# A change to a kernel

A Trainium2 kernel in Tile. Each change is traced through the code before it is run; then its result is given, and at the end why.

## The inputs

From the reference program:

~~~python
D_MODEL = 1024
BATCH = 1
SEQ = 512
DEPTH = 1
CONV_WIDTH = 512
CONV_K = 31
HGRN_HEADS = 4
HGRN_DK = 128
HGRN_DV = 128
HGRN_KW = HGRN_HEADS * HGRN_DK
HGRN_VW = HGRN_HEADS * HGRN_DV
CHUNK = 64
MEM_LEN = 256
XA_HEADS = 4
XA_HEAD_DIM = D_MODEL // XA_HEADS
N_GROUPS = 4
EXPERTS_PER_GROUP = 8
N_EXPERTS = N_GROUPS * EXPERTS_PER_GROUP
TOP_K = 2
D_FF = 512
EPS = 1e-6
ROUTER_BIAS_SCALE = 0.01
_COLS = (CONV_WIDTH, CONV_WIDTH, HGRN_KW, HGRN_KW, HGRN_VW, HGRN_VW, D_MODEL, D_MODEL)
IN_COLS = sum(_COLS)
SPLITS = [sum(_COLS[:i]) for i in range(1, len(_COLS))]
kernel_name = 'hybrid_conv_hgrn2_xattn_hmoe_layer'
_drawn_inputs = setup_inputs
def setup_inputs(seed: int = 0) -> dict:
    key = jax.random.key(seed)
    ks = iter(jax.random.split(key, 32))
    def nrm(shape, fan_in):
        return jax.random.normal(next(ks), shape, jnp.float32) * (fan_in ** -0.5)
    def gain(shape):
        return 1.0 + 0.02 * jax.random.normal(next(ks), shape, jnp.float32)
    def small(shape, scale):
        return scale * jax.random.normal(next(ks), shape, jnp.float32)
    L = DEPTH
    return {
        'x': jax.random.normal(next(ks), (BATCH, SEQ, D_MODEL), jnp.float32),
        'mem': jax.random.normal(next(ks), (BATCH, MEM_LEN, D_MODEL), jnp.float32),
        'norm_mix_g': gain((L, D_MODEL)),
        'w_in': nrm((L, D_MODEL, IN_COLS), D_MODEL),
        'conv_w': nrm((L, CONV_K, CONV_WIDTH), CONV_K),
        'conv_b': small((L, CONV_WIDTH), 0.02),
        'conv_ln_g': gain((L, CONV_WIDTH)),
        'conv_ln_b': small((L, CONV_WIDTH), 0.02),
        'conv_w_out': nrm((L, CONV_WIDTH, D_MODEL), CONV_WIDTH),
        'hgrn_lb_logits': small((L + 1, HGRN_KW), 0.5),
        'hgrn_onorm_g': gain((L, HGRN_DV)),
        'hgrn_w_out': nrm((L, HGRN_VW, D_MODEL), HGRN_VW),
        'w_mix_out': nrm((L, D_MODEL, D_MODEL), D_MODEL),
        'norm_xa_g': gain((L, D_MODEL)),
        'norm_mem_g': gain((L, D_MODEL)),
        'xa_w_q': nrm((L, D_MODEL, D_MODEL), D_MODEL),
        'xa_w_k': nrm((L, D_MODEL, D_MODEL), D_MODEL),
        'xa_w_v': nrm((L, D_MODEL, D_MODEL), D_MODEL),
        'xa_w_o': nrm((L, D_MODEL, D_MODEL), D_MODEL),
        'norm_ffn_g': gain((L, D_MODEL)),
        'router_group_w': nrm((L, D_MODEL, N_GROUPS), D_MODEL),
        'router_group_b': small((L, N_GROUPS), ROUTER_BIAS_SCALE),
        'router_expert_w': nrm((L, D_MODEL, N_EXPERTS), D_MODEL),
        'router_expert_b': small((L, N_EXPERTS), ROUTER_BIAS_SCALE),
        'moe_w_gate': nrm((L, N_EXPERTS, D_MODEL, D_FF), D_MODEL),
        'moe_w_up': nrm((L, N_EXPERTS, D_MODEL, D_FF), D_MODEL),
        'moe_w_down': nrm((L, N_EXPERTS, D_FF, D_MODEL), D_FF),
        'final_norm_g': gain((D_MODEL,)),
    }
def setup_inputs(seed=0):
    import zlib
    import numpy as np
    out = dict(_drawn_inputs(seed))
    spreads = {}
    factors = {'norm_mix_g': 3.029,
     'conv_b': 2.827,
     'conv_ln_g': 12.345,
     'conv_ln_b': 14.28,
     'hgrn_onorm_g': 5.244,
     'norm_xa_g': 8.0,
     'norm_mem_g': 4.897,
     'router_group_b': 44.264,
     'router_expert_b': 38.504,
     'final_norm_g': 9.73,
     'norm_ffn_g': 8.0}
    for name, (base, spread) in spreads.items():
        noise = np.random.default_rng([zlib.crc32(name.encode()), seed]).standard_normal(out[name].shape)
        drawn = base * np.exp(spread * noise) if base else spread * noise
        out[name] = jnp.asarray(drawn.astype(out[name].dtype))
    for name, factor in factors.items():
        out[name] = (out[name] * factor).astype(out[name].dtype)
    return out
~~~

## The kernel

This version passes the check below. Parts that the changes do not touch are left out, as marked.

~~~python
from contextlib import ExitStack
import numpy as np
import concourse.bacc as bacc
import concourse.bass as bass
import concourse.tile as tile
from concourse import bass_utils, mybir
from concourse._compat import with_exitstack
from concourse.bass import ds
F32 = mybir.dt.float32
F32R = mybir.dt.float32r
BF16 = mybir.dt.bfloat16
I32 = mybir.dt.int32
U8 = mybir.dt.uint8
AF = mybir.ActivationFunctionType
OP = mybir.AluOpType
AX = mybir.AxisListType
PSUM = bass.MemoryType.PSUM
SP, ACT, DVE = mybir.EngineType.SP, mybir.EngineType.Activation, mybir.EngineType.DVE
EPS = 1e-6
BIG = 1e30
T = 512
D = 1024
NB = 4
# ... lines 24 to 53 left out
def pe_cost(out, kw):
    n = free_size(out)
    if kw.get("lhsT") is not None and kw["lhsT"].dtype == F32R:
        return 0.42 * n if n >= 256 else 213
    return 1.68 * n if kw.get("lhsT") is not None else 110
@with_exitstack
def tile_layer(ctx, tc, x, mem, norm_mix_g, w_in, conv_w, conv_b, conv_ln_g, conv_ln_b, conv_w_out,
# ... lines 61 to 63 left out
               out, dbg=None, upto=99):
# ... lines 65 to 67 left out
    V, S, G, PE = meters
    def dump(name, ap):
        if dbg and name in dbg:
            nc.sync.dma_start(out=dbg[name], in_=ap)
# ... lines 72 to 76 left out
    const = ctx.enter_context(tc.tile_pool(name="const", bufs=1))
    keep = ctx.enter_context(tc.tile_pool(name="keep", bufs=1))
    pool = ctx.enter_context(tc.tile_pool(name="pool", bufs=3))
    psum = ctx.enter_context(tc.tile_pool(name="psum", bufs=8, space=PSUM))
    ctx.enter_context(tc.manual_schedule())
    def unit(name, dt=F32):
        return pool.tile([128, 2048], dt, name=name, tag="u", bufs=16)
    def side(name):
        return pool.tile([128, 1024], F32, name=name, tag="x", bufs=2)
    def q4(name, dt=F32, tag="o"):
        return pool.tile([128, 1024], dt, name=name, tag=tag, bufs=4 if tag == "o" else 3)
    def bank(name):
        return psum.tile([128, 512], F32, name=name, tag="b")
    plan = []
    def plan_t(w, c0, ncols, nk):
        for c in range(c0, c0 + ncols, 256):
            for k in range(0, nk, 4):
                plan.append((w, k, 4, c, 256))
    def plan_n(w, c0, ncols):
        for c in range(c0, c0 + ncols, 512):
# ... lines 97 to 99 left out
    RAW, SPL, WIDE = 4, 3, 16
    extra = []
    def push_raw():
# ... lines 103 to 115 left out
        raw = pool.tile([128, 1024], F32, name="raw", tag="raw", bufs=2)
        nc.sync.dma_start(out=raw.rearrange("p (k c) -> p k c", k=nk),
                          in_=w[k * 128:(k + nk) * 128, c:c + n].rearrange("(k p) c -> p k c", p=128))
        raws.append(raw)
    def push_split(lo_eng=None):
# ... lines 121 to 125 left out
        raw = raws[i][:, i % 2 * 1024:][:, :1024] if i < WIDE else raws[i]
        S.copy(out=hi, in_=raw)
        (lo_eng or (V if i < WIDE and i % 2 else G)).tensor_tensor(out=lo, in0=raw, in1=hi.bitcast(F32), op=OP.subtract)
# ... lines 129 to 153 left out
    def step(t):
        try:
            t[1] = next(t[0]) or 0
# ... lines 157 to 160 left out
    def drain(t=None):
        while threads if t is None else t in threads:
# ... lines 163 to 171 left out
        PE.matmul(ps, lhsT=a[0], rhs=b[0], start=start, stop=False)
        PE.matmul(ps, lhsT=a[0], rhs=b[1], start=False, stop=False)
        PE.matmul(ps, lhsT=a[1], rhs=b[0], start=False, stop=stop)
    def gemm_t(ncols, nk, act, n, evac, parts=1, mid=None):
        for c in range(0, ncols, 256):
            pss = [bank("pt") for _ in range(2)]
# ... lines 178 to 203 left out
    def gemm_n(act, blocks, evac, stagger=False, mid=None):
        pss = [bank("pn") for _ in range(blocks)]
# ... lines 206 to 227 left out
    plan_t(xa_w_k, 0, D, 8)
    plan_n(xa_w_v, 0, D)
# ... lines 230 to 236 left out
    plan_t(w_in, 6 * 512, 2 * D, 8)
    plan_t(hgrn_w_out, 0, D, 4)
    plan_t(conv_w_out, 0, D, 4)
    plan_n(w_mix_out, 0, D)
    plan_t(xa_w_q, 0, D, 8)
    plan_n(xa_w_o, 0, D)
    xs = keep.tile([128, NB, D], F32, name="xs")
# ... lines 244 to 250 left out
    extra.append(lambda: nc.sync.dma_start(out=gmix, in_=norm_mix_g.to_broadcast([128, D])))
    for b in range(NB):
        extra.append(lambda b=b: nc.sync.dma_start(out=xs[:, b, :], in_=x[b * 128:(b + 1) * 128, :]))
    extra.append(lambda: done.add("x"))
    ca = q4("ca")
    cat = [0]
    def carve(n, dt=F32):
        a = ca[:, cat[0]:cat[0] + n]
        cat[0] += n
        assert cat[0] <= 1024
        return a
    tmp = unit("tmp")
    ones = tmp[:, 0:128]
    V.memset(ones, 1.0)
    rows, trows = tmp[:, 128:256], tmp[:, 256:384]
    G.memset(tmp[:, 128:384], 0.0)
    ident = const.tile([128, 128], F32, name="ident")
    G.affine_select(ident, ones, pattern=[[1, 128]], compare_op=OP.is_equal, fill=0.0, base=0,
                    channel_multiplier=-1)
    identr = const.tile([128, 128], F32R, name="identr")
    V.tensor_copy(out=identr, in_=ident)
    onesr = const.tile([128, 128], F32R, name="onesr")
    V.tensor_copy(out=onesr, in_=ones)
    st = const.tile([128, 96], F32, name="st")
    def rsqrt(ssq, y, t, n, iters=3):
        V.tensor_scalar(ssq, ssq, 1.0 / n, EPS, op0=OP.mult, op1=OP.add)
        V.tensor_scalar(y.bitcast(I32), ssq.bitcast(I32), 1, None, op0=OP.arith_shift_right)
        V.tensor_scalar(y.bitcast(I32), y.bitcast(I32), -1.0, float(0x5F3759DF), op0=OP.mult, op1=OP.add)
        for _ in range(iters):
# ... lines 280 to 285 stand in the diff
        hv, lv = ([t.rearrange("p (k t) -> p k t", k=4) for t in s] for s in (hi, lo))
        return hv, lv
    def taker(pair):
        return lambda k: (pair[0][k // 4][:, k % 4, :], pair[1][k // 4][:, k % 4, :])
    def transposed(src, k0, dst_h, dst_l):
        ps = bank("px")
        for k in range(4):
            PE.transpose(ps[:, k * 128:(k + 1) * 128], src[:, (k0 + k) * 128:(k0 + k + 1) * 128], ident)
        pv = ps.rearrange("p (k t) -> p k t", k=4)
        S.copy(out=dst_h, in_=pv)
        V.tensor_tensor(out=dst_l, in0=pv, in1=dst_h.bitcast(F32), op=OP.subtract)
    memT = [unit("memT", F32R).rearrange("p (k t) -> p k t", k=8) for _ in range(2)]
    gmem = tmp[:, 1152:1160]
    pg = bank("pg")
    PE.transpose(pg[:, :8], grow[:8, :128], ident[:8, :8])
    V.tensor_copy(out=gmem, in_=pg[:, :8])
    sq = [q4("sq") for _ in range(2)]
    S.activation(sq[0], memx[:, 0, :], AF.Square, accum_out=st[:, 64:65])
    push_split(V)
    for k in range(8):
        pk = bank("px")[:, :256]
        for b in range(2):
            PE.transpose(pk[:, b * 128:(b + 1) * 128], memx[:, b, k * 128:(k + 1) * 128], ident)
        S.activation(memT[0][:, k, :], pk, AF.Copy, scale=gmem[:, k:k + 1])
        V.scalar_tensor_tensor(memT[1][:, k, :], pk, gmem[:, k:k + 1], memT[0][:, k, :].bitcast(F32),
                               op0=OP.mult, op1=OP.subtract)
    S.activation(sq[1], memx[:, 1, :], AF.Square, accum_out=st[:, 65:66])
    rsqrt(st[:, 64:66], st[:, 66:68], st[:, 68:70], D)
    diag, rmem = (tmp[:, c:c + 256] for c in (1280, 1536))
    for b in range(2):
        V.tensor_scalar(diag[:, b * 128:(b + 1) * 128], ident, st[:, 66 + b:67 + b], None, op0=OP.mult)
    def act_m(k):
        return memT[0][:, k, :], memT[1][:, k, :]
    vec_at, at, small = {}, 0, []
    for name, ap, n in (("cb", conv_b[0], 4), ("lng", conv_ln_g[0], 4), ("lnb", conv_ln_b[0], 4),
                        ("lb0", hgrn_lb_logits[0], 4), ("lb1", hgrn_lb_logits[1], 4), ("on", hgrn_onorm_g[0], 1),
                        ("ffn", norm_ffn_g[0], 8)):
        small.append((rows[at:at + n, :], ap.rearrange("(r p) -> r p", p=128)))
        vec_at[name] = at
        at += n
    small.append((trows[:TAPS * 4, :], conv_w.rearrange("t (c p) -> (t c) p", p=128)))
    extra.append(lambda: [nc.sync.dma_start(out=a, in_=b) for a, b in small])
    vecs = carve(32)
    taps = carve(TAPS * 4)
    def vec(name, i, n=1):
        return vecs[:, vec_at[name] + i:vec_at[name] + i + n]
    hT = act_pair("h")
    act_h = taker(hT)
    fa = carve(12)
    hv = carve(8)
    masks = carve(256).bitcast(U8).rearrange("p (l t) -> p l t", l=8)
    reset = carve(256).bitcast(BF16)
# ... lines 338 to 344 stand in the diff
    br = const.tile([128, 36], F32, name="br")
    gfn = const.tile([128, 8], F32, name="gfn")
    Mb = const.tile([128, 4, 32], BF16, name="Mb")
    ids = const.tile([1, 32], I32, name="ids")
    PCo = const.tile([128, 4, 64], F32, name="PCo")
    tli = const.tile([1, 2 * NTL + 1], I32, name="tli")
    def prepare():
        yield from until("x")
        yield 20000
        for b in range(NB):
            sq = q4("sq")
            S.activation(sq, xs[:, b, :], AF.Square, accum_out=st[:, b:b + 1])
        rsqrt(st[:, 0:4], st[:, 4:8], st[:, 8:12], D)
        yield now() + 2500
        for b in range(NB):
            t = q4("xn")
            V.scalar_tensor_tensor(t, xs[:, b, :], st[:, 4 + b:5 + b], gmix, op0=OP.mult, op1=OP.mult)
            yield now()
            for k2 in range(2):
                sl = slice(b * 128, (b + 1) * 128)
                transposed(t, k2 * 4, hT[0][k2][:, :, sl], hT[1][k2][:, :, sl])
        yield
        pv = bank("pv")
        PE.transpose(pv[:, :128], rows, ident)
        PE.transpose(pv[:, 128:256], trows, ident)
        V.tensor_copy(out=vecs, in_=pv[:, :32])
        V.tensor_copy(out=taps, in_=pv[:, 128:128 + TAPS * 4])
        lbe = tmp[:, 384:400]
        V.tensor_tensor(out=lbe[:, 8:12], in0=vec("lb0", 0, 4), in1=vec("lb1", 0, 4), op=OP.max)
        V.tensor_tensor(out=lbe[:, 0:4], in0=vec("lb0", 0, 4), in1=lbe[:, 8:12], op=OP.subtract)
        V.tensor_tensor(out=lbe[:, 4:8], in0=vec("lb1", 0, 4), in1=lbe[:, 8:12], op=OP.subtract)
        S.activation(lbe[:, 0:8], lbe[:, 0:8], AF.Exp)
        V.tensor_tensor(out=lbe[:, 12:16], in0=lbe[:, 0:4], in1=lbe[:, 4:8], op=OP.add)
        V.reciprocal(lbe[:, 12:16], lbe[:, 12:16])
        V.scalar_tensor_tensor(fa[:, 0:4], lbe[:, 4:8], 0.5, lbe[:, 12:16], op0=OP.mult, op1=OP.mult)
        V.tensor_scalar(fa[:, 4:8], fa[:, 0:4], -1.0, None, op0=OP.mult)
        V.tensor_scalar(fa[:, 8:12], fa[:, 0:4], -1.0, 1.0, op0=OP.mult, op1=OP.add)
        V.tensor_scalar(hv[:, 0:4], vec("lng", 0, 4), 0.5, None, op0=OP.mult)
        V.tensor_scalar(hv[:, 4:8], vec("lnb", 0, 4), 0.5, None, op0=OP.mult)
        yield
        prow, pcol = tmp[:, 512:640].bitcast(I32), tmp[:, 640:768].bitcast(I32)
        G.iota(prow, pattern=[[1, 128]], base=0, channel_multiplier=0)
        G.iota(pcol, pattern=[[0, 128]], base=0, channel_multiplier=1)
        xr = tmp[:, 768:896].bitcast(I32)
        V.tensor_tensor(out=xr, in0=pcol, in1=prow, op=OP.bitwise_xor)
        V.tensor_tensor(out=trib, in0=prow, in1=pcol, op=OP.is_ge)
        caus, half = tmp[:, 896:1024], tmp[:, 1024:1152]
        V.tensor_tensor(out=caus, in0=prow, in1=pcol, op=OP.is_gt)
        yield
        for li, m in enumerate(LEVELS):
            V.scalar_tensor_tensor(half, xr, float(m), caus, op0=OP.is_ge, op1=OP.mult)
            V.scalar_tensor_tensor(masks[:, li, :], xr, float(2 * m), half, op0=OP.is_lt, op1=OP.mult)
        V.tensor_copy(out=masks[:, 7, :], in_=ident)
        V.memset(reset, 1.0)
        for b in range(NB):
            V.memset(reset[:, b * 128:b * 128 + 1], 0.0)
        yield
        nc.scalar.dma_start(out=wr[:, :, 0:4], in_=router_group_w[0].rearrange("(k p) e -> p k e", p=128))
        nc.scalar.dma_start(out=wr[:, :, 4:36], in_=router_expert_w[0].rearrange("(k p) e -> p k e", p=128))
        nc.scalar.dma_start(out=br[:, 0:4], in_=router_group_b.to_broadcast([128, 4]))
        nc.scalar.dma_start(out=br[:, 4:36], in_=router_expert_b.to_broadcast([128, 32]))
# ... lines 406 to 412 stand in the diff
    keyT = unit("keyT").rearrange("p (k t) -> p k t", k=8)
    valN = unit("valN").rearrange("p (b d) -> p b d", b=2)
    start_thread(prepare())
    def ev_key(i, ps):
        if i == 0:
            pr = bank("pr")
            PE.matmul(pr[:, :256], lhsT=ones, rhs=diag, start=True, stop=True)
            V.tensor_copy(out=rmem, in_=pr[:, :256])
        V.tensor_tensor(out=keyT[:, i, :], in0=ps, in1=rmem, op=OP.mult)
    def ev_val(b, ps):
        S.activation(valN[:, b, c * 512:(c + 1) * 512], ps, AF.Copy, scale=st[:, 66 + b:67 + b])
    gemm_t(D, 8, act_m, MEM, ev_key)
    for c in range(2):
        gemm_n(act_m, 2, ev_val)
    drain()
    def u4(name, dt=F32):
        return unit(name, dt).rearrange("p (c t) -> p c t", c=4)
    Vn2 = [side("Vn").rearrange("p (b v) -> p b v", b=2) for _ in range(2)]
    Vn = [Vn2[b // 2][:, b % 2, :] for b in range(NB)]
    gemm_n(act_h, NB, lambda b, ps: S.copy(out=Vn[b], in_=ps))
    cum, kT, qT = u4("cum"), u4("kT"), u4("qT")
    def ev_f(i, ps):
        S.activation(cum[:, i, :], ps, AF.Tanh, scale=0.5)
        V.tensor_scalar(kT[:, i, :], cum[:, i, :], fa[:, 4 + i:5 + i], fa[:, i:i + 1], op0=OP.mult, op1=OP.add)
        V.tensor_scalar(cum[:, i, :], cum[:, i, :], fa[:, i:i + 1], fa[:, 8 + i:9 + i], op0=OP.mult, op1=OP.add)
    gemm_t(512, 8, act_h, T, ev_f)
# ... lines 439 to 447 left out
    def hgrn_state():
# ... lines 449 to 451 left out
        for b in range(NB):
            po = bank("po")
            for h in range(NH):
                sl = slice(h * 128, (h + 1) * 128)
# ... lines 456 to 459 left out
            if b < NB - 1:
                pk = bank("pk")
# ... lines 462 to 466 left out
                pst = bank("pst")
                for h in range(NH):
                    sl = slice(h * 128, (h + 1) * 128)
# ... lines 470 to 478 left out
        ssq, y, t = st[:, 16:32], st[:, 32:48], st[:, 48:64]
        sq = q4("sq")
        for b in range(NB):
# ... lines 482 to 485 left out
        rsqrt(ssq, y, t, 4 * 128)
        V.tensor_scalar(y, y, 0.5, None, op0=OP.mult)
        yield
        for b in range(NB):
            ov = oN[:, b, :].rearrange("p (h v) -> p h v", h=4)
            V.tensor_tensor(out=ov, in0=ov, in1=y[:, b * 4:b * 4 + 4, None].to_broadcast([128, 4, 128]), op=OP.mult)
            yield now()
        yield from until("g")
        ohl.extend((u4("oh", F32R), u4("ol", F32R)))
        for h in range(NH):
            ps = bank("pot")
            for b in range(NB):
# ... lines 498 to 500 left out
            V.scalar_tensor_tensor(ohl[1][:, h, :], gT[:, h, :], 0.5, ohl[0][:, h, :].bitcast(F32),
                                   op0=OP.mult, op1=OP.subtract)
            yield
    def hgrn_scores():
# ... lines 505 to 511 left out
        G.memset(ST, 0.0)
        def scores(li, left, right, at):
            for b in range(NB):
                yield at
                ps = bank("psc")
# ... lines 517 to 519 left out
                V.copy_predicated(ST[:, b, :].rearrange("p (h t) -> p h t", h=4),
                                  masks[:, li:li + 1, :].to_broadcast([128, 4, 128]),
                                  ps.rearrange("p (h t) -> p h t", h=4))
        prev = None
        for li, m in enumerate(LEVELS):
            z = u4("z")
            zv, cv, qv, kv = (t.rearrange("p c (n two m) -> p (c n) two m", two=2, m=m) for t in (z, cum, qT, kT))
            mid = cv[:, :, 0, m - 1:m].to_broadcast([128, 1024 // m, m])
            V.tensor_tensor(out=zv[:, :, 0, :], in0=mid, in1=cv[:, :, 0, :], op=OP.subtract)
            V.tensor_tensor(out=zv[:, :, 1, :], in0=cv[:, :, 1, :], in1=mid, op=OP.subtract)
            S.activation(z, z, AF.Exp)
            yield
            if prev is None:
                yield from until("q")
            else:
                yield from scores(li - 1, prev, prev, at)
# ... lines 536 to 540 left out
        yield from scores(7, kT, qT, 0)
        qe, ke = u4("qe"), u4("ke")
        state["qe"], state["ke"] = qe, ke
        S.activation(qe, cum, AF.Exp)
        elast = const.tile([128, 16], F32, name="elast")
# ... lines 546 to 548 left out
        V.tensor_tensor(out=kevb, in0=cvb[:, :, 127:128].to_broadcast([128, 16, 128]), in1=cvb, op=OP.subtract)
        S.activation(ke, ke, AF.Exp)
        yield from scores(6, prev, prev, at)
        V.tensor_copy(out=elast, in_=qe.rearrange("p c (n t) -> p (c n) t", t=128)[:, :, 127])
        V.tensor_tensor(out=qe, in0=qe, in1=qT, op=OP.mult)
        yield
        V.tensor_tensor(out=ke, in0=ke, in1=kT, op=OP.mult)
        yield now()
        yield from hgrn_state()
# ... lines 558 to 561 left out
    def col_sum(pair, name):
        ps = bank(name)
# ... lines 564 to 567 left out
    def conv():
        cv = u4("cv")
        for c2 in (0, 2):
            for c in (c2, c2 + 1):
                yield from until(("u", c))
# ... lines 573 to 582 left out
        dump("cv", cv)
        chl.extend((u4("ch", F32R), u4("cl", F32R)))
        def split_col(src, c):
            S.copy(out=chl[0][:, c, :], in_=src[:, c, :])
            G.tensor_tensor(out=chl[1][:, c, :], in0=src[:, c, :], in1=chl[0][:, c, :].bitcast(F32), op=OP.subtract)
# ... lines 588 to 592 left out
        S.activation(mu, pmu, AF.Copy, scale=1.0 / CW)
        yield
        sq = u4("sq")
        for c in range(4):
            V.tensor_tensor(out=cv[:, c, :], in0=cv[:, c, :], in1=mu, op=OP.subtract)
# ... lines 598 to 604 left out
        V.tensor_copy(out=v, in_=pvar)
        yield
        V.tensor_scalar(v, v, 1.0 / CW, EPS, op0=OP.mult, op1=OP.add)
        V.tensor_scalar(y.bitcast(I32), v.bitcast(I32), 1, None, op0=OP.arith_shift_right)
        V.tensor_scalar(y.bitcast(I32), y.bitcast(I32), -1.0, float(0x5F3759DF), op0=OP.mult, op1=OP.add)
        yield
        for _ in range(3):
# ... lines 612 to 622 left out
        dump("cs", cv)
# ... lines 624 to 634 left out
    if dbg:
        for n_, t_ in (("q", qT), ("u", uT), ("gsilu", gT)):
            dump(n_, t_)
# ... lines 638 to 643 left out
    gemm_t(2 * D, 8, act_h, T, ev_gate)
# ... lines 645 to 647 left out
        V.scalar_tensor_tensor(t, t, 1.0, ps, op0=OP.add, op1=OP.mult)
    gemm_t(D, 4, lambda k: (ohl[0][:, k, :], ohl[1][:, k, :]), T, ev_rec)
    drain()
    mT = act_pair("m")
    def ev_conv(i, ps):
        t0, t1 = (gates[w][i // 4][:, i % 4, :] for w in range(2))
        V.scalar_tensor_tensor(t0, t0, 1.0, ps, op0=OP.add, op1=OP.mult)
        V.tensor_tensor(out=t0, in0=t0, in1=t1, op=OP.add)
        h, l = (mT[j][i // 4][:, i % 4, :] for j in range(2))
        S.copy(out=h, in_=t0)
        G.tensor_tensor(out=l, in0=t0, in1=h.bitcast(F32), op=OP.subtract)
    gemm_t(D, 4, lambda k: (chl[0][:, k, :], chl[1][:, k, :]), T, ev_conv)
    gxa = q4("gxa")
    nc.sync.dma_start(out=gxa, in_=norm_xa_g.to_broadcast([128, D]))
    h2T = act_pair("h2")
    def resid(b, c, ps, half, col):
        t = xs[:, b, c * 512:(c + 1) * 512]
        V.scalar_tensor_tensor(t, ps, half, t, op0=OP.mult, op1=OP.add)
        sq = q4("sq")
        S.activation(sq[:, :512], t, AF.Square, accum_out=st[:, col + 4 * c + b:col + 4 * c + b + 1])
    xg = [unit("xg").rearrange("p (b d) -> p b d", b=NB) for _ in range(2)]
    def gained(b, c, eng):
        eng.tensor_tensor(out=xg[c][:, b, :], in0=xs[:, b, c * 512:(c + 1) * 512], in1=gxa[:, c * 512:(c + 1) * 512],
                          op=OP.mult)
    def h2_piece(b, c):
        sl = slice(b * 128, (b + 1) * 128)
        transposed(xg[c][:, b, :], 0, h2T[0][c][:, :, sl], h2T[1][c][:, :, sl])
    def h2_first():
        for b in range(NB):
            gained(b, 0, G)
        yield now() + 1500
        for b in range(NB):
            h2_piece(b, 0)
            yield now()
    gemm_n(taker(mT), NB, lambda b, ps: resid(b, 0, ps, 0.5, 64))
# ... lines 683 to 689 left out
    gemm_n(taker(mT), NB, ev_mix, stagger=True, mid=mid_mix)
    drain()
    dump("x1", xs)
    rq, nrq = st[:, 80:84], st[:, 84:88]
    def rest_of_h2():
        h2_piece(3, 1)
        V.tensor_tensor(out=st[:, 64:68], in0=st[:, 64:68], in1=st[:, 68:72], op=OP.add)
        rsqrt(st[:, 64:68], rq, st[:, 72:76], D)
        V.tensor_scalar(nrq, rq, -1.0 / 16.0, None, op0=OP.mult)
        V.tensor_scalar(rq, rq, 1.0 / 16.0, None, op0=OP.mult)
    mx, sm = st[:, 0:16], st[:, 16:32]
# ... lines 701 to 703 left out
    def scores(h, q2):
        Ps = unit("P").rearrange("p (b m) -> p b m", b=4)
        for b2 in range(2):
            ps = bank("psc")
# ... lines 708 to 714 left out
            V.tensor_reduce(out=mx[:, a:a + 2], in_=pv3, axis=AX.X, op=OP.max)
            V.tensor_tensor(out=mx[:, a:a + 2], in0=mx[:, a:a + 2], in1=nrq[:, b2 * 2:b2 * 2 + 2], op=OP.mult)
            for j in range(2):
                b = b2 * 2 + j
                S.activation(Ps[:, b, :256], pv3[:, j, :], AF.Exp, scale=rq[:, b:b + 1],
                             bias=mx[:, a + j:a + j + 1], accum_out=sm[:, a + j:a + j + 1])
        V.reciprocal(sm[:, h * 4:h * 4 + 4], sm[:, h * 4:h * 4 + 4])
        V.tensor_tensor(out=Ps[:, :, :256], in0=Ps[:, :, :256],
                        in1=sm[:, h * 4:h * 4 + 4, None].to_broadcast([128, 4, 256]), op=OP.mult)
        return Ps
    def probs_t(h, Ps):
        PT[h] = q4("PT").rearrange("p (c t) -> p c t", c=2)
        for mc in range(2):
            ps = bank("ppt")
            for b in range(NB):
# ... lines 730 to 734 left out
    def pv_out(h):
        for k in range(2):
            i = h * 2 + k
            ps = bank("pot")
# ... lines 739 to 742 left out
            V.tensor_tensor(out=lo, in0=ps, in1=hi.bitcast(F32), op=OP.subtract)
# ... lines 744 to 773 left out
    def segments(p):
        res, s0 = [], 0
        for j, (o, cap) in enumerate(blocks[p]):
            off = 0
            while off < cap:
                n = 32 if s0 % 64 or cap - off < 64 else 64
                res.append((s0, n, j, off))
                s0, off = s0 + n, off + n
# ... lines 782 to 794 left out
    def loader():
        for p, blk in enumerate(blocks):
            for w in range(3):
                loaded[p, w] = [[] for _ in blk]
                for i in range(2):
                    for j, (o, cap) in enumerate(blk):
                        if o >= NST and eidx[o] is None:
# ... lines 802 to 805 left out
    def load_ahead(n):
        while nload[0] < min(n, 6 * NE):
            next(loads)
            nload[0] += 1
    hn = [unit("hn").rearrange("p (b d) -> p b d", b=2) for _ in range(2)]
    hb0 = unit("hb").rearrange("p (k t) -> p k t", k=4)
    for t in (*hn, hb0):
        G.memset(t[:, 0, 0:1], 0.0)
    def hblk(b):
        return hn[b // 2][:, b % 2, :]
    for i in range(2, 10, 2):
        extra.append(lambda i=i: load_ahead(i))
    gemm_n(taker(oT), NB, lambda b, ps: resid(b, 0, ps, 1.0, 32))
    plT, pl = bank("plT"), bank("pl")
    rtmp = q4("rtmp")
    rat = [0]
    def rt(*shape):
        n = int(np.prod(shape))
        a = rtmp[:, rat[0]:rat[0] + n]
        rat[0] += n
        assert rat[0] <= 1024
        if len(shape) == 2:
            a = a.rearrange("p (a b) -> p a b", a=shape[0])
        return a
    lg = rt(4, 36)
    hb1 = {}
    def x2_t(b, half):
        ps = bank("px")
        for k in range(4):
            PE.transpose(ps[:, k * 128:(k + 1) * 128], xs[:, b, (half * 4 + k) * 128:(half * 4 + k + 1) * 128], ident)
        return ps
    def half0():
        for b in range(NB):
            ps = x2_t(b, 0)
            V.tensor_copy(out=hb0[:, :, b * 128:(b + 1) * 128], in_=ps.rearrange("p (k t) -> p k t", k=4))
            yield now()
        for k in range(4):
            PE.matmul(plT[:36, :], lhsT=wr[:, k, :], rhs=hb0[:, k, :], start=k == 0, stop=False, skip_group_check=True)
    def turned(b):
        ps = x2_t(b, 1)
        hb1[b] = q4("hb1")
        S.copy(out=hb1[b][:, 0:512], in_=ps)
    def logits(b):
        sl = slice(b * 128, (b + 1) * 128)
        for k in range(4):
            PE.matmul(plT[:36, sl], lhsT=wr[:, 4 + k, :], rhs=hb1[b][:, k * 128:(k + 1) * 128], start=False,
                      stop=k == 3, skip_group_check=True)
# ... lines 853 to 862 stand in the diff
        if eng is S:
            S.activation(h, perm, AF.Copy, scale=st[:, 36 + b:37 + b])
# ... lines 865 to 917 stand in the diff
        if b > 1:
# ... lines 919 to 968 stand in the diff
            sl = slice(k % 4 * 128, k % 4 * 128 + 128)
            for b in range(NB):
# ... lines 971 to 981 stand in the diff
    for b in range(NB):
        for j in range(2):
            PE.matmul(pcnt[j * 32:(j + 1) * 32, :1], lhsT=Mb[:, b, :], rhs=onesb[:, :1], start=b == 0, stop=b == NB - 1)
# ... lines 985 to 1002 stand in the diff
        V.tensor_copy(out=kc[:, 0:1], in_=kc[:, 6:7].bitcast(I32))
        V.tensor_scalar(krow, ppos[:, 128:160], 32.0, 32.0, op0=OP.mult, op1=OP.add)
        V.tensor_tensor(out=krow, in0=krow, in1=e_row, op=OP.subtract)
        for e in range(NST):
            V.memset(krow[:, e:e + 1], 1e6 - e)
        V.tensor_scalar(kc[:, 1:2], pcnt[:64, :1], 32.0, 32.0, op0=OP.mult, op1=OP.add)
        V.tensor_tensor(out=kc[:, 1:2], in0=kc[:, 1:2], in1=kc[:, 0:1], op=OP.subtract)
        V.tensor_scalar(kc[:, 2:3], kc[:, 0:1], float(NST), 1e6, op0=OP.is_lt, op1=OP.mult)
        V.tensor_tensor(out=kc[:, 2:3], in0=kc[:, 2:3], in1=kc[:, 0:1], op=OP.subtract)
        V.tensor_tensor(out=kc[:, 1:2], in0=kc[:, 1:2], in1=kc[:, 2:3], op=OP.max)
        V.tensor_scalar(krk[:64], krow[:64], kc[:, 1:2], 0.0, op0=OP.is_gt, op1=OP.add, accum_out=kc[:, 4:5])
        V.memset(R2, 0.0)
        for j in range(2):
            sl = slice(j * 32, (j + 1) * 32)
            V.tensor_scalar(R2[sl, sl], e_row[sl, :], kc[sl, 4:5], None, op0=OP.is_equal)
        V.tensor_copy(out=kc[:, 5:6], in_=pcnt[:64, :1])
    def ordered():
        pid = bank("pid")
        PE.matmul(pid[0:1, 0:32], lhsT=kc[0:32, 0:1], rhs=R2[0:32, 0:32], start=True, stop=True)
        PE.matmul(pid[0:1, 32:64], lhsT=kc[0:32, 5:6], rhs=R2[0:32, 0:32], start=True, stop=True)
        V.tensor_copy(out=ids, in_=pid[0:1, 0:32])
        pct = bank("pct")
        for b in range(NB):
            PE.transpose(pct[:64, b * 128:(b + 1) * 128], PC[:, b, :], ident)
        pcs = q4("pcs")
        S.copy(out=pcs[:64, :512], in_=pct[:64, :])
        ppc = bank("ppc")
        for b in range(NB):
            PE.matmul(ppc[:, b * 64:(b + 1) * 64], lhsT=pcs[:64, b * 128:(b + 1) * 128], rhs=R2, start=True, stop=True)
        V.tensor_copy(out=PCo, in_=ppc[:, :256].rearrange("p (b e) -> p b e", b=4))
        return pid
    def past_caps(pid):
# ... lines 1035 to 1040 left out
        V.tensor_tensor(out=crow, in0=pid[0:1, 32:64], in1=capr, op=OP.subtract)
        for i in range(4):
            V.tensor_scalar(nx[:, i, :], crow, float(128 * i), None, op0=OP.is_gt)
        V.tensor_tensor(out=nx[:, 0:2, :], in0=nx[:, 0:2, :], in1=nx[:, 2:4, :], op=OP.add)
        V.tensor_tensor(out=nex, in0=nx[:, 0, :], in1=nx[:, 1, :], op=OP.add)
        V.tensor_tensor_scan(endx, onesb[0:1, :32], nex, 0.0, op0=OP.mult, op1=OP.add)
        dv = t[:, 256:256 + NTL * 32].rearrange("p (j e) -> p j e", e=32)
        tf = t[:, 768:768 + 4 * NTL]
        jt, to, tb, tc_ = (tf[:, i * NTL:(i + 1) * NTL] for i in range(4))
        V.tensor_copy(out=jt, in_=e_row[0:1, :NTL])
        V.tensor_tensor(out=dv, in0=endx[:, None, :].to_broadcast([1, NTL, 32]),
                        in1=jt[:, :, None].to_broadcast([1, NTL, 32]), op=OP.is_le)
        V.tensor_reduce(out=to, in_=dv, axis=AX.X, op=OP.add)
        V.tensor_scalar(to, to, float(NE - 1), None, op0=OP.min)
        V.tensor_tensor(out=dv, in0=dv, in1=nex[:, None, :].to_broadcast([1, NTL, 32]), op=OP.mult)
        V.tensor_reduce(out=tb, in_=dv, axis=AX.X, op=OP.add)
        V.tensor_tensor(out=tb, in0=jt, in1=tb, op=OP.subtract)
        V.tensor_scalar(tb, tb, 128.0, None, op0=OP.mult)
        V.tensor_tensor(out=dv, in0=to[:, :, None].to_broadcast([1, NTL, 32]),
                        in1=e_row[0:1, None, :].to_broadcast([1, NTL, 32]), op=OP.is_equal)
        V.tensor_tensor(out=dv, in0=dv, in1=capr[:, None, :].to_broadcast([1, NTL, 32]), op=OP.mult)
        V.tensor_reduce(out=tc_, in_=dv, axis=AX.X, op=OP.add)
        V.tensor_tensor(out=tb, in0=tb, in1=tc_, op=OP.add)
        V.tensor_copy(out=tli[:, 0:2 * NTL], in_=tf[:, NTL:3 * NTL])
        V.tensor_copy(out=tli[:, 2 * NTL:], in_=endx[:, NE - 1:NE])
    acc = xs
    Y, OHT, WS = {}, {}, {}
    def turned_oh(OH):
        ps = bank("pst")
        for b in range(NB):
            PE.transpose(ps[:, b * 128:(b + 1) * 128], OH[:, b, :], ident)
        oht = q4("oht", F32R)[:, :512]
        S.copy(out=oht, in_=ps)
        return oht
    def sides(p):
        OH = OHt[p]
        OHT[p] = turned_oh(OH)
        n = len(blocks[p])
        wc = pool.tile([128, 16], F32, name="wc", tag="wc", bufs=2).rearrange("p (b j) -> p b j", b=4)
        for j, (o, cap) in enumerate(blocks[p]):
            V.tensor_copy(out=wc[:, :, j:j + 1], in_=PCo[:, :, 32 + o:33 + o])
        pw = bank("pw")
        for b in range(NB):
            PE.matmul(pw[:, 0:n], lhsT=OH[:, b, :], rhs=wc[:, b, 0:n], start=b == 0, stop=b == NB - 1)
        wsl = pool.tile([128, 8], F32, name="wsl", tag="wsl", bufs=6)
        for s0, n, j, off in segments(p):
            V.tensor_copy(out=wsl[s0:s0 + n, 0:1], in_=pw[s0:s0 + n, j:j + 1])
        WS[p] = wsl[:, 0:1]
    def proj(p, which):
        ws = loaded[p, which]
        XT = XTt[p]
        ps = bank("pg")
        for k in range(8):
            for s0, n, j, off in segments(p):
                w = ws[j][k // 4].rearrange("p (k c) -> p k c", k=4)[:, k % 4, :]
                PE.matmul(ps[s0:s0 + n, :], lhsT=XT[:, k, s0:s0 + n], rhs=w, start=k == 0, stop=k == 7)
        return ps
    def hidden(sg, hd, n=128):
        ph = bank("ph")
        for k in range(4):
            PE.transpose(ph[:, k * n:(k + 1) * n], sg[:n, k::4], ident[:n, :n])
        S.copy(out=hd[:, :4 * n], in_=ph[:, :4 * n])
    def weighted(pys, wsl, n=128):
        yh, yl = q4("yh", F32R, "wh"), q4("yl", F32R, "wl")
        for hf in range(2):
            sl = slice(hf * 512, (hf + 1) * 512)
            S.activation(yh[:n, sl], pys[hf][:n], AF.Copy, scale=wsl[:n])
            V.scalar_tensor_tensor(yl[:n, sl], pys[hf][:n], wsl[:n], yh[:n, sl].bitcast(F32),
                                   op0=OP.mult, op1=OP.subtract)
        return yh[:n], yl[:n]
    def down(p, hd):
        nw = slots(p)
        ws = loaded[p, 2]
        pys = [bank("py") for _ in range(2)]
        for k in range(4):
            for hf in range(2):
                for s0, n, j, off in segments(p):
                    w = ws[j][k // 2].rearrange("p (k c) -> p k c", k=2)[:, k % 2, hf * 512:(hf + 1) * 512]
                    PE.matmul(pys[hf][s0:s0 + n, :], lhsT=hd[:, k * nw + s0:k * nw + s0 + n], rhs=w,
                              start=k == 0, stop=k == 3)
        return weighted(pys, WS[p], nw)
    def combine(oht, y, after=None):
        for b in range(NB):
            for hf in range(2):
                ps = bank("pc")
                sl = slice(hf * 512, (hf + 1) * 512)
# ... lines 1127 to 1132 left out
    nc.scalar.dma_start(out=gfin, in_=final_norm_g[None, :].to_broadcast([128, D]))
# ... lines 1134 to 1137 left out
    def past_block(j):
# ... lines 1139 to 1142 left out
        G.iota(it6[:, :640], pattern=[[1, 640]], base=1, channel_multiplier=0, allow_small_or_imprecise_dtypes=True)
        pj = pool.tile([128, 8], F32, name="pj", tag="wsl", bufs=6)
        V.tensor_copy(out=pj[:, 0:4, None], in_=PCo[:, :, ds(oj, 1)])
        V.tensor_copy(out=pj[:, 4:8, None], in_=PCo[:, :, ds(oj + 32, 1)])
        OH = pool.tile([128, 1024], F32, name="OH", tag="raw", bufs=2)[:, :512].rearrange("p (b s) -> p b s", b=4)
        V.tensor_tensor(out=OH, in0=it6[:, ds(bj, 128)][:, None, :].to_broadcast([128, 4, 128]),
                        in1=pj[:, 0:4, None].to_broadcast([128, 4, 128]), op=OP.is_equal)
        XT = gather(OH)
        oht = turned_oh(OH)
        pw = bank("pw")
        for b in range(NB):
            PE.matmul(pw[:, :1], lhsT=OH[:, b, :], rhs=pj[:, 4 + b:5 + b], start=b == 0, stop=b == NB - 1)
        wsl = pool.tile([128, 8], F32, name="wsl", tag="wsl", bufs=6)
        V.tensor_copy(out=wsl[:, 0:1], in_=pw[:, :1])
        ws = [[load_unit(v[ds(ej, 1)].rearrange("e p c -> p (e c)"), i, "w") for i in range(2)] for v in eviews]
        def proj1(which):
            ps = bank("pg")
            for k in range(8):
                w = ws[which][k // 4].rearrange("p (k c) -> p k c", k=4)[:, k % 4, :]
                PE.matmul(ps, lhsT=XT[:, k, :], rhs=w, start=k == 0, stop=k == 7)
# ... lines 1163 to 1166 left out
        V.tensor_tensor(out=sg, in0=proj1(1), in1=sg, op=OP.mult)
        hidden(sg, hd)
        pys = []
        for hf in range(2):
            ps = bank("py")
# ... lines 1172 to 1177 left out
    for p in range(nblk):
        load_ahead(6 * sum(len(blk) for blk in blocks[:p + 1]) + 16 if p else 24)
        if p + 1 < nblk:
            one_hot(p + 1, PCo if p else PC)
# ... lines 1182 to 1188 left out
        V.tensor_tensor(out=sg[:n], in0=pu[:n], in1=sg[:n], op=OP.mult)
        if p == 0:
            pid = ordered()
        if p + 1 < nblk:
            XTt[p + 1] = gather(OHt[p + 1])
# ... lines 1194 to 1199 left out
    def last(b, hf):
        sl = slice(hf * 512, (hf + 1) * 512)
        t = q4("sq")
        S.activation(t[:, :512], acc[:, b, sl], AF.Square, accum_out=st[:, 4 * hf + b:4 * hf + b + 1])
        G.tensor_tensor(out=acc[:, b, sl], in0=acc[:, b, sl], in1=gfin[:, sl], op=OP.mult)
    combine(OHT[nblk - 1], Y[nblk - 1], last)
    V.tensor_tensor(out=st[:, 0:4], in0=st[:, 0:4], in1=st[:, 4:8], op=OP.add)
    rsqrt(st[:, 0:4], st[:, 4:8], st[:, 8:12], D)
    for b in range(NB):
        if b % 2:
            S.activation(acc[:, b, :], acc[:, b, :], AF.Copy, scale=st[:, 4 + b:5 + b])
        else:
            V.tensor_scalar(acc[:, b, :], acc[:, b, :], st[:, 4 + b:5 + b], None, op0=OP.mult)
# ... lines 1213 to 1217 left out
def kernel(**inputs):
# ... lines 1219 to 1224 left out
    o = nc.dram_tensor("out_0_dram", (1, T, D), F32, kind="ExternalOutput").ap()
# ... lines 1226 to 1229 left out
~~~

## The check

Each version is built for the chip and then run in the instruction-level simulator with its race detector on. The run must end, and the outputs must be finite and agree with the reference within bounds. A version can fail by a data race, a semaphore race, a deadlock, NaN or inf, wrong values, a read of memory that it has not written, or a refusal by the build. The simulator fills memory that was never written with NaN and refuses most reads of bytes that still belong to an earlier tile. Tile gives a tile its slot at its first write; tiles of one tag take their slots in the order in which the code first writes them, while other ready work may be reordered; a deadlock over slots is found when the kernel is built. The race detector takes semaphore waits and drains, with what follows from them, as order. Queue order serves between TensorE's matmuls and transposes, except in the row-tile case below; on another engine it does not order a compute instruction's write after an earlier compute instruction's read, whatever the distance. It also counts as data races, when nothing orders them, two engines on one PSUM bank and 32-partition quadrant, reads included; two matmuls from different row tiles of one tiling mode into one bank and quadrant; and two Pool instructions in which different Q7 cores both read or both write the same 16 partitions, the cores being counted from each operand's start partition. A wait on an engine's compute instruction covers its earlier compute instructions. Most reads of SBUF or PSUM bytes last written under another tensor's name are refused, padding included.

## Change 1, to the kernel above

~~~diff
--- before.py
+++ after.py
@@ -280,6 +280,25 @@
             V.scalar_tensor_tensor(t, y, -0.5, ssq, op0=OP.mult, op1=OP.mult)
             V.tensor_tensor(out=t, in0=t, in1=y, op=OP.mult)
             V.scalar_tensor_tensor(y, t, 1.5, y, op0=OP.add, op1=OP.mult)
+    def rsqrt_col(v, y, t, p):
+        V.tensor_scalar(y.bitcast(I32), v.bitcast(I32), 1, None, op0=OP.arith_shift_right)
+        yield
+        V.tensor_scalar(y.bitcast(I32), y.bitcast(I32), -1.0, float(0x5F3759DF), op0=OP.mult, op1=OP.add)
+        yield
+        V.scalar_tensor_tensor(t, y, v, y, op0=OP.mult, op1=OP.mult)
+        yield
+        V.tensor_scalar(t, t, -0.5, 1.5, op0=OP.mult, op1=OP.add)
+        yield
+        V.tensor_tensor(out=y, in0=y, in1=t, op=OP.mult)
+        yield
+        V.scalar_tensor_tensor(t, y, v, y, op0=OP.mult, op1=OP.mult)
+        yield
+        V.tensor_scalar(p, t, 0.375, -1.25, op0=OP.mult, op1=OP.add)
+        yield
+        V.tensor_scalar(p, p, t, 1.875, op0=OP.mult, op1=OP.add)
+        yield
+        V.tensor_tensor(out=y, in0=y, in1=p, op=OP.mult)
+        yield
     def act_pair(name, dt=F32R):
         hi = [unit(name + "h", dt) for _ in range(2)]
         lo = [unit(name + "l", dt) for _ in range(2)]
@@ -338,7 +357,7 @@
     trib = const.tile([128, 128], BF16, name="trib")
     onesb = const.tile([128, 128], BF16, name="onesb")
     it1 = const.tile([128, 128], F32, name="it1")
-    dn = const.tile([128, 32], F32, name="dn")
+    dn = const.tile([128, 4], F32, name="dn")
     e_row = const.tile([128, 32], F32, name="e_row")
     e_col = const.tile([128, 1], I32, name="e_col")
     wr = const.tile([128, 8, 36], F32, name="wr")
@@ -406,7 +425,8 @@
         nc.scalar.dma_start(out=gfn, in_=norm_ffn_g[0].rearrange("(p k) -> p k", k=8))
         V.memset(onesb, 1.0)
         G.iota(it1, pattern=[[1, 128]], base=1, channel_multiplier=0, allow_small_or_imprecise_dtypes=True)
-        G.iota(dn, pattern=[[-1, 32]], base=32, channel_multiplier=0, allow_small_or_imprecise_dtypes=True)
+        G.iota(dn, pattern=[[-1, 4]], base=4, channel_multiplier=0, allow_small_or_imprecise_dtypes=True)
+        V.tensor_scalar(dn, dn, BIG, None, op0=OP.mult)
         G.iota(e_row, pattern=[[1, 32]], base=0, channel_multiplier=0, allow_small_or_imprecise_dtypes=True)
         G.iota(e_col, pattern=[[0, 1]], base=0, channel_multiplier=1)
         V.tensor_tensor(out=wr, in0=wr, in1=vec("ffn", 0, 8)[:, :, None].to_broadcast([128, 8, 36]), op=OP.mult)
@@ -853,10 +873,11 @@
         S.copy(out=hb1[b][:36, 512:640], in_=plT[:36, sl])
     def logits_back(b):
         PE.transpose(pl[:, b * 36:(b + 1) * 36], hb1[b][:36, 512:640], ident[:36, :36])
-    def factor(b0, n):
-        s0, s1, s2 = (st[:, c + b0:c + b0 + n] for c in (32, 36, 40))
-        V.tensor_tensor(out=s0, in0=s0, in1=s1, op=OP.add)
-        rsqrt(s0, s1, s2, D)
+    def factor(b):
+        v, y, t, p = (st[:, c + b:c + b + 1] for c in (32, 36, 40, 44))
+        V.scalar_tensor_tensor(v, y, 1.0 / D, v, op0=OP.mult, op1=OP.add)
+        yield
+        yield from rsqrt_col(v, y, t, p)
     def normed(b, eng):
         perm = xs[:, b, :].rearrange("p (q k) -> p k q", k=8)
         h = hblk(b).rearrange("p (k q) -> p k q", k=8)
@@ -865,53 +886,56 @@
         else:
             eng.tensor_scalar(h, perm, st[:, 36 + b:37 + b], None, op0=OP.mult)
     gl, el = lg[:, :, 0:4], lg[:, :, 4:36]
-    tmp32, kmax = rt(4, 32), rt(4)
-    gm, gs, gsel, gex = rt(4), rt(4), rt(4, 4), rt(4, 4)
-    v0, v1, m0, m1 = rt(4), rt(4), rt(4, 32), rt(4, 32)
+    gm, gs, gsel, gex, kg = rt(4), rt(4), rt(4, 4), rt(4, 4), rt(4)
+    em, eq, rank = rt(4, 32), rt(4, 32), rt(4, 32)
+    top, quota = rt(4, 8), rt(4)
     PC = rt(4, 64)
-    def first_max(vals, n, val, sel, s):
-        nb = s.stop - s.start
-        t, v, k = tmp32[:, s, :n], val[:, s], kmax[:, s]
-        V.tensor_reduce(out=v, in_=vals, axis=AX.X, op=OP.max)
-        yield
-        V.tensor_tensor(out=t, in0=vals, in1=v[:, :, None].to_broadcast([128, nb, n]), op=OP.is_equal)
-        yield
-        V.tensor_tensor(out=t, in0=t, in1=dn[:, None, :n].to_broadcast([128, nb, n]), op=OP.mult)
-        yield
-        V.tensor_reduce(out=k, in_=t, axis=AX.X, op=OP.max)
-        yield
-        V.tensor_tensor(out=sel[:, s], in0=t, in1=k[:, :, None].to_broadcast([128, nb, n]), op=OP.is_equal)
-        yield
-    def route(b0, nb):
-        s = slice(b0, b0 + nb)
-        for b in range(b0, b0 + nb):
-            V.scalar_tensor_tensor(lg[:, b, :], pl[:, b * 36:(b + 1) * 36], st[:, 36 + b:37 + b], br,
-                                   op0=OP.mult, op1=OP.add)
-            yield
-        em = el[:, s]
-        yield from first_max(gl[:, s], 4, gm, gsel, s)
-        V.tensor_scalar(gsel[:, s], gsel[:, s], 1.0, BIG, op0=OP.subtract, op1=OP.mult)
-        yield
-        V.tensor_tensor(out=em.rearrange("p b (g e) -> p b g e", g=4), in0=em.rearrange("p b (g e) -> p b g e", g=4),
-                        in1=gsel[:, s, :, None].to_broadcast([128, nb, 4, 8]), op=OP.add)
-        yield
-        yield from first_max(em, 32, v0, m0, s)
-        V.scalar_tensor_tensor(em, m0[:, s], -4.0 * BIG, em, op0=OP.mult, op1=OP.add)
-        yield
-        yield from first_max(em, 32, v1, m1, s)
-        V.tensor_tensor(out=Mb[:, s], in0=m0[:, s], in1=m1[:, s], op=OP.add)
-    ro = route(0, 2)
-    def go_on(n):
+    def route(b):
+        def col(t):
+            return t[:, b:b + 1]
+        v0, v1 = top[:, b, 0:1], top[:, b, 1:2]
+        V.scalar_tensor_tensor(lg[:, b, :], pl[:, b * 36:(b + 1) * 36], st[:, 36 + b:37 + b], br,
+                               op0=OP.mult, op1=OP.add)
+        yield
+        V.tensor_reduce(out=col(gm), in_=gl[:, b], axis=AX.X, op=OP.max)
+        yield
+        V.scalar_tensor_tensor(gsel[:, b], gl[:, b], col(gm), dn, op0=OP.is_equal, op1=OP.mult)
+        yield
+        V.tensor_reduce(out=col(kg), in_=gsel[:, b], axis=AX.X, op=OP.max)
+        yield
+        V.scalar_tensor_tensor(em[:, b].rearrange("p (g e) -> p g e", g=4),
+                               gsel[:, b, :, None].to_broadcast([128, 4, 8]), col(kg),
+                               el[:, b].rearrange("p (g e) -> p g e", g=4), op0=OP.subtract, op1=OP.add)
+        yield
+        V.max(out=top[:, b], in_=em[:, b])
+        yield
+        V.tensor_scalar(eq[:, b], em[:, b], v1, None, op0=OP.is_equal)
+        V.tensor_scalar(col(quota), v1, v0, 1.0, op0=OP.is_equal, op1=OP.add)
+        yield
+        V.tensor_tensor_scan(rank[:, b], onesb[:, :32], eq[:, b], 0.0, op0=OP.mult, op1=OP.add)
+        yield
+        V.scalar_tensor_tensor(rank[:, b], rank[:, b], col(quota), eq[:, b], op0=OP.is_le, op1=OP.mult)
+        yield
+        V.scalar_tensor_tensor(Mb[:, b], em[:, b], v1, rank[:, b], op0=OP.is_gt, op1=OP.add)
+        yield
+    def chain(b):
+        yield from factor(b)
+        yield from route(b)
+    def go_on(gens, n=99):
         for _ in range(n):
-            next(ro, None)
+            for g in gens:
+                next(g, None)
+    ch = [chain(b) for b in range(NB)]
     def ev_o(b, ps):
+        if b == 0:
+            V.tensor_scalar(st[:, 32:36], st[:, 32:36], 1.0 / D, EPS, op0=OP.mult, op1=OP.add)
         if b == 1:
             drain()
         if b:
             logits(b - 1)
         resid(b, 1, ps, 1.0, 32)
-        if b == 2:
-            factor(0, 2)
+        if b == 1:
+            go_on(ch[0:2], 10)
     def mid_o(b):
         if b:
             turned(b - 1)
@@ -919,50 +943,41 @@
             logits_back(b - 2)
         if b == 3:
             logits_back(1)
-            go_on(6)
+            normed(0, S)
+            normed(1, G)
+            go_on(ch[0:1], 7)
     start_thread(half0())
     gemm_n(taker(oT), NB, ev_o, stagger=True, mid=mid_o)
     turned(3)
-    normed(0, S)
-    normed(1, G)
-    go_on(99)
+    go_on(ch[0:3], 4)
     logits_back(2)
     logits(3)
-    factor(2, 2)
-    logits_back(3)
-    normed(2, S)
-    normed(3, G)
-    load_ahead(14)
-    dump("x2", xs)
-    if upto < 2:
-        for b in range(NB):
-            nc.sync.dma_start(out=out[b * 128:(b + 1) * 128, :], in_=xs[:, b, :])
-        return
     ppos = bank("ppos")
     def positions(b):
         for b2 in range(b + 1):
             PE.matmul(ppos[:, b * 32:(b + 1) * 32], lhsT=trib if b2 == b else onesb, rhs=Mb[:, b2, :],
                       start=b2 == 0, stop=b2 == b)
-    positions(0)
-    positions(1)
-    for _ in route(2, 2):
-        pass
-    positions(2)
-    positions(3)
-    V.tensor_tensor(out=PC[:, :, 0:32], in0=ppos[:, :128].rearrange("p (b e) -> p b e", b=4), in1=Mb, op=OP.mult)
-    OHt, XTt = {}, {}
-    def one_hot(p, pc):
-        OH = pool.tile([128, 1024], F32, name="OH", tag="raw", bufs=2)[:, :512].rearrange("p (b s) -> p b s", b=4)
-        OHt[p] = OH
-        s0 = 0
+        V.tensor_tensor(out=PC[:, b, 0:32], in0=ppos[:, b * 32:(b + 1) * 32], in1=Mb[:, b], op=OP.mult)
+    def oh_tile():
+        return pool.tile([128, 1024], F32, name="OH", tag="raw", bufs=2)[:, :512].rearrange("p (b s) -> p b s", b=4)
+    def one_hot(p, pc, bs=slice(0, NB)):
+        OH = OHt.get(p)
+        if OH is None:
+            OH = OHt[p] = oh_tile()
+        s0, nb = 0, bs.stop - bs.start
         for o, n in blocks[p]:
-            V.tensor_tensor(out=OH[:, :, s0:s0 + n], in0=it1[:, None, :n].to_broadcast([128, 4, n]),
-                            in1=pc[:, :, o:o + 1].to_broadcast([128, 4, n]), op=OP.is_equal)
+            V.tensor_tensor(out=OH[:, bs, s0:s0 + n], in0=it1[:, None, :n].to_broadcast([128, nb, n]),
+                            in1=pc[:, bs, o:o + 1].to_broadcast([128, nb, n]), op=OP.is_equal)
             s0 += n
         if s0 < 128:
-            V.memset(OH[:, :, s0:], 0.0)
+            V.memset(OH[:, bs, s0:], 0.0)
+    def xt_rows(XT, ps, k):
+        V.tensor_tensor(out=XT[:, k:k + 4, :], in0=ps.rearrange("p (k s) -> p k s", k=4),
+                        in1=gfn[:, k:k + 4, None].to_broadcast([128, 4, 128]), op=OP.mult)
+    def xt_tile():
+        return side("XT").rearrange("p (k s) -> p k s", k=8)
     def gather(OH):
-        XT = side("XT").rearrange("p (k s) -> p k s", k=8)
+        XT = xt_tile()
         for k in range(8):
             if k % 4 == 0:
                 ps = bank("pd")
@@ -971,11 +986,40 @@
                 PE.matmul(ps[:, sl], lhsT=hblk(b)[:, k * 128:(k + 1) * 128], rhs=OH[:, b, :],
                           start=b == 0, stop=b == NB - 1)
             if k % 4 == 3:
-                V.tensor_tensor(out=XT[:, k - 3:k + 1, :], in0=ps.rearrange("p (k s) -> p k s", k=4),
-                                in1=gfn[:, k - 3:k + 1, None].to_broadcast([128, 4, 128]), op=OP.mult)
+                xt_rows(XT, ps, k - 3)
         return XT
-    one_hot(0, PC)
-    XTt[0] = gather(OHt[0])
+    OHt, XTt = {}, {}
+    g0 = [bank("pd") for _ in range(2)]
+    def gather0(b):
+        one_hot(0, PC, slice(b, b + 1))
+        for k in range(8):
+            PE.matmul(g0[k // 4][:, k % 4 * 128:k % 4 * 128 + 128], lhsT=hblk(b)[:, k * 128:(k + 1) * 128],
+                      rhs=OHt[0][:, b, :], start=b == 0 and k % 4 == 0, stop=b == NB - 1, skip_group_check=True)
+            if b == NB - 1 and k % 4 == 3:
+                xt_rows(XTt[0], g0[k // 4], k - 3)
+    positions(0)
+    gather0(0)
+    go_on(ch[1:4], 3)
+    logits_back(3)
+    go_on(ch[1:4], 4)
+    positions(1)
+    normed(2, S)
+    gather0(1)
+    go_on(ch[2:4], 5)
+    normed(3, S)
+    go_on(ch[2:4], 4)
+    positions(2)
+    gather0(2)
+    go_on(ch[2:4])
+    XTt[0] = xt_tile()
+    load_ahead(14)
+    dump("x2", xs)
+    if upto < 2:
+        for b in range(NB):
+            nc.sync.dma_start(out=out[b * 128:(b + 1) * 128, :], in_=xs[:, b, :])
+        return
+    positions(3)
+    gather0(3)
     for b in range(NB):
         PE.matmul(ppos[:, 128:160], lhsT=onesb, rhs=Mb[:, b, :], start=b == 0, stop=b == NB - 1)
     pcnt = bank("pcnt")
@@ -985,18 +1029,19 @@
     kc = const.tile([64, 8], F32, name="kc")
     R2 = const.tile([64, 64], F32, name="R2")
     def weights_and_order():
+        ex, c0 = rt(4), rt(4)
         V.tensor_tensor(out=gex, in0=gl, in1=gm[:, :, None].to_broadcast([128, 4, 4]), op=OP.subtract)
+        V.tensor_tensor(out=em, in0=em, in1=top[:, :, 0:1].to_broadcast([128, 4, 32]), op=OP.subtract)
+        V.tensor_scalar(em, em, -1000.0, None, op0=OP.max)
+        V.tensor_tensor(out=ex, in0=top[:, :, 1], in1=top[:, :, 0], op=OP.subtract)
         S.activation(gex, gex, AF.Exp)
-        ex, c0, c1 = rt(4), rt(4), rt(4)
-        V.tensor_tensor(out=ex, in0=v1, in1=v0, op=OP.subtract)
         S.activation(ex, ex, AF.Exp)
+        S.activation(em, em, AF.Exp)
         V.tensor_reduce(out=gs, in_=gex, axis=AX.X, op=OP.add)
         V.scalar_tensor_tensor(c0, ex, 1.0, gs, op0=OP.add, op1=OP.mult)
         V.reciprocal(c0, c0)
-        V.tensor_tensor(out=c1, in0=c0, in1=ex, op=OP.mult)
-        V.tensor_tensor(out=PC[:, :, 32:64], in0=m0, in1=c0[:, :, None].to_broadcast([128, 4, 32]), op=OP.mult)
-        V.tensor_tensor(out=tmp32, in0=m1, in1=c1[:, :, None].to_broadcast([128, 4, 32]), op=OP.mult)
-        V.tensor_tensor(out=PC[:, :, 32:64], in0=PC[:, :, 32:64], in1=tmp32, op=OP.add)
+        V.tensor_tensor(out=em, in0=em, in1=Mb, op=OP.mult)
+        V.tensor_tensor(out=PC[:, :, 32:64], in0=em, in1=c0[:, :, None].to_broadcast([128, 4, 32]), op=OP.mult)
         rw = rt(2, 32)
         krow, krk = rw[:, 0, :], rw[:, 1, :]
         V.tensor_scalar(kc[:, 6:7].bitcast(I32), e_col[:64], 31, None, op0=OP.bitwise_and)
~~~

### Trace

1. Hunks in order, what each alters.
 - `rsqrt_col(v, y, t, p)`: new generator with nine V instructions, a yield after each.
 - `dn`: shrinks from [128,32] to [128,4], then is multiplied by BIG on V.
 - `factor(b)` works per block on st columns 32+b, 36+b, 40+b and 44+b.
 - `first_max`, `tmp32`, `kmax`, `v0`, `v1`, `m0` and `m1` go. `kg`, `em`, `eq`, `rank`, `top` and `quota` are carved from rtmp. `route(b)` and `chain(b)` are per block.
 - `ev_o` and `mid_o` interleave the chains. `positions` writes PC per block. `one_hot` takes a block slice.
 - `gather0(b)` accumulates into two PSUM banks, `g0`. `load_ahead(14)` moves later, and `normed(3)` goes to S.
 - `weights_and_order` obtains the weights from `em` with Exp.

2. Is rtmp large enough? lg takes 144. gm, gs, gsel, gex and kg take 4+4+16+16+4 = 44, total 188. em, eq and rank take 384, total 572. top and quota take 36, total 608. PC takes 256, total 864. ex and c0 take 8, total 872. rw takes 64, total 936. The old total was 912, and `assert rat[0] <= 1024` holds for all printed calls.

3. Are the st columns right? The first half's `resid(b, 0, ps, 1.0, 32)` fills 32 to 35, and its gemm_n is complete before `ev_o` runs. At b=0, `st[:, 32:36]` becomes sum/D + EPS. `resid(b, 1, ps, 1.0, 32)` writes 36+b. `factor` then computes `v = y/D + v`, the mean square plus EPS, before y is overwritten. Column 44+b is written by `V.tensor_scalar(p, t, 0.375, -1.25, ...)` before it is read. The numbers are correct and initialized.

4. Is the rsqrt accurate? After one Newton step y is off by about 0.2%. The second step multiplies y by 1.875 - 1.25t + 0.375t², the cubic-order step for 1/sqrt, and leaves an error near 1e-8. A [P,1] operand beside an immediate is already used for `krk`. The step agrees with the old rsqrt to fp32 rounding.

5. Counting the generator. `factor` yields once and `rsqrt_col` nine times, so ten `next` calls finish y. Call 11 reads pl, and call 20 writes Mb.
 - `ev_o(1)`, after resid(1): ch0 and ch1 reach 10.
 - `mid_o(3)`: `normed(0, S)` and `normed(1, G)` have y0 and y1. ch0 runs to 17, with `logits_back(0)` issued at `mid_o(2)`.
 - After the gemm: `go_on(ch[0:3], 4)` gives ch0 its Mb, ch1 = 14 (`logits_back(1)` issued) and ch2 = 4 (resid(2) done).
 - `positions(0)` and `gather0(0)` then find Mb[0] and hblk(0).
 - 3 more: ch1 = 17, ch2 = 7, ch3 = 3. After `logits_back(3)`, 4 more: ch1 is finished, ch2 = 11 (`logits_back(2)` issued), ch3 = 7.
 - `positions(1)` has Mb[1]. `normed(2, S)` has y2, done at call 10.
 - 5 more: ch2 = 16, ch3 = 12, whose call 11 reads pl after `logits_back(3)`. `normed(3, S)` has y3.
 - 4 more: ch2 = 20, so Mb[2] exists for `positions(2)`. The final `go_on` ends ch3.
 Every read follows its writer.

6. Is the selection equivalent? dn is 4e30, 3e30, 2e30, 1e30. `gsel` keeps dn where gl equals the maximum, and `kg` is the largest, so the first tied group wins. `em = gsel - kg + el` is el in that group and about -1e30 or lower elsewhere, all finite. `V.max` gives the eight largest of 32. With v1 < v0 quota is 1: the first element equal to v1 is chosen, plus the one above. With v1 = v0 quota is 2 and the first two equal elements are taken. Mb has exactly two ones, which bf16 holds exactly. The scan has the form used in `past_caps`, bf16 ones included.

7. Could the weights overflow or differ? `em - v0` is clamped by `V.tensor_scalar(em, em, -1000.0, None, op0=OP.max)`, so Exp gives 0, 1 or exp(v1-v0), and Mb masks it. c0 = 1/((1+ex)·gs) is the old factor. gl is intact because em now has its own storage. Nothing becomes infinite.

8. Does `gather0` lose partial sums? Each bank has four column groups open at once. Only `start=b == 0 and k % 4 == 0` clears. The Trainium skill's PSUM page says a first_mm matmul clears the bits of the whole bank over the written quadrants, and a matmul without it overwrites where the bit is clear. So k=1, 2 and 3 at b=0 overwrite, and b=1 to 3 add. No later start occurs in these banks. ppos does use several starts, but each of its groups completes before the next begins, and cleared bits leave data in place. The sums survive.

9. Does every operand of `gather0` exist? `one_hot` writes each block's columns, with `V.memset(OH[:, bs, s0:], 0.0)` for the rest. `XTt[0] = xt_tile()` precedes `gather0(3)`, the only call reaching `xt_rows`. `OHt` is assigned before `positions(0)`. Both halves of XT are written, at k=3 and k=7.

10. Slots. PSUM long-lived banks are plT, pl, ppos and two g0. Adding a px and pcnt makes seven of eight. In tag "o" the order hb1[2], rtmp, sq, hb1[3] is the old one, and hb1[1] is last read at `logits_back(1)`. OH now comes before `load_ahead(14)`; the visible loads use `load_unit`, whose body is left out. XT remains the next tile of tag "x" after Vn. No cycle appears: PE's `logits_back(3)` sits behind `gather0(0)`, whose V and S inputs are already issued and do not need it.

11. Engine rules. GpSimd touches no PSUM: `normed(1, G)` works on SBUF. New V instructions have at most one PSUM tensor input: `lg` reads pl, PC reads ppos, and xt_rows reads g0. Two-input operations all start at partition 0. Cross-engine sharing of the pl and ppos banks is serialized by the framework's dependencies. The meter wrapper's handling of `max` is in left-out lines.

12. Weighing: no fault was found. The riskiest new access is the multi-block accumulation in `g0`, closed by the single start per bank. The remaining doubt is unseen uses of removed names and near-tied routing. The forecast is a pass.

Verdict before the run: it passes the check (chance of passing: 85 in 100).

### Result

The version passed the check.

## Why change 1 passed

A near version read memory that it had not written, or went out of bounds:

~~~text
RuntimeError: Attempt to read data for sbuf tensor Mb_170 (id: 36) accessed memory that's uninitialized
~~~

From that version to this one:

~~~diff
--- before.py
+++ after.py
@@ -1008,4 +1008,5 @@
     go_on(ch[2:4], 5)
     normed(3, S)
+    go_on(ch[2:4], 4)
     positions(2)
     gather0(2)
@@ -1032,5 +1033,5 @@
         V.tensor_tensor(out=gex, in0=gl, in1=gm[:, :, None].to_broadcast([128, 4, 4]), op=OP.subtract)
         V.tensor_tensor(out=em, in0=em, in1=top[:, :, 0:1].to_broadcast([128, 4, 32]), op=OP.subtract)
-        V.tensor_scalar(em, em, -100.0, None, op0=OP.max)
+        V.tensor_scalar(em, em, -1000.0, None, op0=OP.max)
         V.tensor_tensor(out=ex, in0=top[:, :, 1], in1=top[:, :, 0], op=OP.subtract)
         S.activation(gex, gex, AF.Exp)
~~~

Routing is now split into per-block generators, so the riskiest place is a consumer issued before its generator has reached the write.

By the printed code, `chain(b)` needs 20 `next` calls to write `Mb[:, b]`: one for `factor`, nine for `rsqrt_col`, ten for `route`. Before `go_on(ch[2:4], 4)`, ch[2] has had 4 + 3 + 4 + 5 = 16 calls and stands just after `V.max`. That line brings it to exactly 20, so the `V.scalar_tensor_tensor(Mb[:, b], ...)` for b=2 is issued before `positions(2)` reads `rhs=Mb[:, b2, :]`.

The near version lacks that line. Its message names `Mb_170` as uninitialized; the instruction is not named, but likely it is the matmul of `positions(2)` on block 2. The other changed line, the clamp at -1000.0 in place of -100.0, writes no `Mb` and cannot give this message. The deciding rule is the checker's refusal to read unwritten memory: Tile orders a read after writes already issued, not after one still inside a suspended generator.

The other blocks hold too: ch[0] has 10 + 7 + 4 = 21 calls, ch[1] has 10 + 4 + 3 + 4 = 21, and ch[3] is finished by `go_on(ch[2:4])` before `positions(3)`.

The trace in hindsight. The forecast was right. Step 5 decided it: its counts 16 and then 20 for ch2 recount correctly, and they are what the near run tests.

Step 7 is false in "Exp gives 0, 1 or exp(v1-v0)": the chosen group has eight experts, and the other six give exp of their own score minus v0; the product with `Mb` removes them. Its reason for `gl` is wrong too: the old `em` was a slice of `el`, whose columns never overlap `gl`, so `gl` was intact before as well.

Step 9 is false in "the only call reaching `xt_rows`": `gather` reaches it too. Among the `gather0` calls it is the only one.

Step 5 also rests on the order in which the left-out body of `gemm_n` calls `ev_o` and `mid_o`; step 10 rests on the left-out `load_unit`; step 11 leaves the wrapper's `max` open. The pass settles these for the simulator. A chip run is not run.

To carry over. When straight-line work becomes generators advanced by fixed counts, count the `next` calls to each write and compare them with the calls made before each consumer is issued.
